# A change to a kernel

A Trainium2 kernel in Tile. Each change is traced through the code before it is run; then its result is given, and at the end why.

## The inputs

From the reference program:

~~~python
D_MODEL = 1024
BATCH = 1
SEQ = 256
DEPTH = 1
HEAD_DIM = 64
MOBA_HEADS = 8
MOBA_BLOCK = 256
MOBA_TOPK = 3
MOBA_Q_CHUNK = 8
DSA_HEADS = 8
DSA_TOPK = 256
DSA_Q_CHUNK = 16
IDX_HEADS = 8
IDX_DIM = 64
MEM_LEN = 256
X_HEADS = 4
X_HEAD_DIM = 128
ROPE_THETA = 10000.0
RMS_EPS = 1e-6
N_BRANCH = 3
MOBA_W = MOBA_HEADS * HEAD_DIM
DSA_W = DSA_HEADS * HEAD_DIM
X_W = X_HEADS * X_HEAD_DIM
IN_SIZES = (MOBA_W, MOBA_W, MOBA_W, MOBA_W, DSA_W, DSA_W, DSA_W, DSA_W,
            IDX_HEADS * IDX_DIM, IDX_DIM, IDX_HEADS, X_W, X_W, N_BRANCH * D_MODEL)
IN_WIDTH = 4 * MOBA_W + 4 * DSA_W + IDX_HEADS * IDX_DIM + IDX_DIM + IDX_HEADS + 2 * X_W + N_BRANCH * D_MODEL
kernel_name = 'hybrid_moba_dsa_xattn_gated_block'
NEG_INF = -jnp.inf
_drawn_inputs = setup_inputs
def setup_inputs(seed: int = 0) -> dict:
    key = jax.random.key(seed)
    ks = jax.random.split(key, 12)
    f32 = jnp.float32
    nrm = lambda k, shape, s: jax.random.normal(k, shape, f32) * s
    return {
        'x': nrm(ks[0], (BATCH, SEQ, D_MODEL), 1.0),
        'mem': nrm(ks[1], (BATCH, MEM_LEN, D_MODEL), 1.0),
        'g_in': 1.0 + nrm(ks[2], (DEPTH, D_MODEL), 0.02),
        'w_in': nrm(ks[3], (DEPTH, D_MODEL, IN_WIDTH), D_MODEL ** -0.5),
        'b_merge': nrm(ks[4], (DEPTH, N_BRANCH * D_MODEL), 0.1),
        'g_mem': 1.0 + nrm(ks[5], (DEPTH, D_MODEL), 0.02),
        'w_mem_kv': nrm(ks[6], (DEPTH, D_MODEL, 2 * X_W), D_MODEL ** -0.5),
        'w_up_moba': nrm(ks[7], (DEPTH, MOBA_W, D_MODEL), MOBA_W ** -0.5),
        'w_up_dsa': nrm(ks[8], (DEPTH, DSA_W, D_MODEL), DSA_W ** -0.5),
        'w_up_cross': nrm(ks[9], (DEPTH, X_W, D_MODEL), X_W ** -0.5),
        'w_out': nrm(ks[10], (DEPTH, D_MODEL, D_MODEL), D_MODEL ** -0.5),
        'g_final': 1.0 + nrm(ks[11], (D_MODEL,), 0.02),
    }
def setup_inputs(seed=0):
    import zlib
    import numpy as np
    out = dict(_drawn_inputs(seed))
    spreads = {}
    factors = {'g_in': 5.924, 'b_merge': 8.0, 'g_mem': 8.0, 'g_final': 2.828}
    for name, (base, spread) in spreads.items():
        noise = np.random.default_rng([zlib.crc32(name.encode()), seed]).standard_normal(out[name].shape)
        drawn = base * np.exp(spread * noise) if base else spread * noise
        out[name] = __import__('jax').numpy.asarray(drawn.astype(out[name].dtype))
    for name, factor in factors.items():
        out[name] = (out[name] * factor).astype(out[name].dtype)
    return out
~~~

## The kernel

This version passes the check below.

~~~python
from collections import defaultdict
from contextlib import ExitStack
import concourse.bass as bass
import concourse.tile as tile
from concourse import mybir
from concourse._compat import with_exitstack
F32 = mybir.dt.float32
F32R = mybir.dt.float32r
AF = mybir.ActivationFunctionType
OP = mybir.AluOpType
AX = mybir.AxisListType
P = 128
S = 256
D = 1024
NK = D // P
NH = 8
HD = 64
XH = 4
TOPK = 64
EPS = 1e-6
NEG = -1e30
TAKEN = -3e38
IN_BLOCKS = [
    ("i0", [(4096, 256), (4672, 8)]),
    ("i1", [(4352, 256), (4608, 64)]),
    ("mq0", [(0, 256)]),
    ("mq1", [(256, 256)]),
    ("mk0", [(512, 256)]),
    ("mk1", [(768, 256)]),
    ("mv", [(1024, 512)]),
    ("dq0", [(2048, 256)]),
    ("dq1", [(2304, 256)]),
    ("dk0", [(2560, 256)]),
    ("dk1", [(2816, 256)]),
    ("dv", [(3072, 512)]),
    ("xq0", [(4680, 256)]),
    ("xq1", [(4936, 256)]),
    ("mg0", [(1536, 256)]),
    ("mg1", [(1792, 256)]),
    ("dg0", [(3584, 256)]),
    ("dg1", [(3840, 256)]),
    ("xg0", [(5192, 256)]),
    ("xg1", [(5448, 256)]),
] + [(f"l{b}{c}", [(5704 + 1024 * b + 256 * c, 256)]) for b in range(3) for c in range(4)]
SPLIT_AHEAD = 3
LOAD_AHEAD = 6
WRAW = 4
WARM = 9
HALVED = 3
POOL_SINES = ("mq", "mk", "dq")
POOL_SUMS = ("mk",)
CROSS = 2
MSTART = 6.5
XSTART = 1.5
DSTART = 6
STACKS = (("mq", 18, 20), ("mk", 23.5, 25), ("dq", 33, 34.5), ("dk", 35, 36.5))
def block_places(blocks, nk):
    places, at = {}, 0
    for name, parts in blocks:
        n = sum(c for _, c in parts)
        places[name] = (at, n)
        at += P * nk * n
    return places
class Steps:
    def __init__(self):
        self.steps = []
        self.side = defaultdict(list)
        self.first = {}
        self.end = {}
    def add(self, load, mm):
        self.steps.append((load, mm))
    def at(self, step, fn, *args):
        self.side[step].append((fn, args))
@with_exitstack
def hybrid_layer_kernel(
    ctx: ExitStack,
    tc: tile.TileContext,
    x: bass.AP,
    xT: bass.AP,
    memT: bass.AP,
    x0g: bass.AP,
    w_in: bass.AP,
    w_kv: bass.AP,
    w_up: bass.AP,
    w_out: bass.AP,
    g_final: bass.AP,
    consts: bass.AP,
    out: bass.AP,
):
    nc = tc.nc
    const = ctx.enter_context(tc.tile_pool(name="const", bufs=1))
    raws = ctx.enter_context(tc.tile_pool(name="raws", bufs=4))
    ws = ctx.enter_context(tc.tile_pool(name="ws", bufs=SPLIT_AHEAD + 2))
    work = ctx.enter_context(tc.tile_pool(name="work", bufs=2))
    keep = ctx.enter_context(tc.tile_pool(name="keep", bufs=1))
    psum = ctx.enter_context(tc.tile_pool(name="psum", bufs=1, space=bass.MemoryType.PSUM))
    ctx.enter_context(tc.manual_schedule(engines={mybir.EngineType.PE, mybir.EngineType.Pool}))
    in_places = block_places(IN_BLOCKS, NK)
    plan = Steps()
    at = plan.at
    def k4(nm, dt=F32):
        return keep.tile([P, 4, S], dt, name=nm, tag="t4", bufs=7)
    def v4(nm):
        return keep.tile([P, 4, S], F32, name=nm, tag="v4", bufs=2)
    cst = const.tile([P, 512], F32, name="cst")
    x_first = const.tile([P, S + 2 * NK + 24], F32, name="x_first")
    ones = const.tile([P, P], F32, name="ones")
    eps_t = const.tile([P, 1], F32, name="eps_t")
    tab = const.tile([P, 2, P], F32, name="tab")
    tabT = const.tile([P, 2, S], F32, name="tabT")
    bias_c = const.tile([P, 3 * P], F32, name="bias_c")
    iw = const.tile([P, 2, NH], F32, name="iw")
    rB = const.tile([P, S], F32, name="rB")
    mB = const.tile([P, S], F32, name="mB")
    xs_rstd = const.tile([P, 2], F32, name="xs_rstd")
    ident_r = const.tile([P, P], F32R, name="ident_r")
    x_rstd = const.tile([P, 2], F32, name="x_rstd")
    m_rstd = const.tile([P, 2], F32, name="m_rstd")
    tab0 = cst[:, 0:256].rearrange("p (t c) -> p t c", t=2)
    ident = cst[:, 256:384]
    causal = cst[:, 384:512]
    acts = {}
    def load_act(src_t, gcol, nm, pair):
        if pair == 0:
            acts[nm, "raw"] = raws.tile([P, NK, S], F32, name=f"{nm}T", tag="xr", bufs=1)
            acts[nm] = [
                keep.tile([P, NK, S], F32R, name=f"{nm}{p}", tag=f"{nm}{p}") for p in ("hi", "lo")
            ]
        hi, lo = acts[nm]
        raw = acts[nm, "raw"][:, 2 * pair : 2 * pair + 2, :]
        if nm == "x" and pair == 0:
            nc.sync.dma_start(x_first, x0g)
            load_weights(0, 0)
            nc.sync.dma_start(raw[:, 1, :], src_t[:, 1, :])
            load_weights(0, 1)
        else:
            nc.sync.dma_start(raw, src_t[:, 2 * pair : 2 * pair + 2, :])
        return lambda: split_act(raw, hi, lo, gcol, pair, nm)
    def split_act(raw, hi, lo, gcol, pair, nm):
        for j in range(2):
            k = 2 * pair + j
            g = x_first[:, S + gcol + k : S + gcol + k + 1]
            src = x_first[:, 0:S] if nm == "x" and k == 0 else raw[:, j, :]
            nc.scalar.activation(hi[:, k, :], src, AF.Copy, scale=g)
            nc.vector.scalar_tensor_tensor(
                lo[:, k, :], src, g, hi[:, k, :].bitcast(F32),
                op0=OP.mult, op1=OP.subtract,
            )
        square_sum(raw, nm, pair)
    def square_sum(raw, nm, pair):
        if pair == 0:
            acts[nm, "sq"] = work.tile([P, 2, S], F32, name=f"{nm}sq", tag="pt")
            for j in range(2):
                src = x_first[:, 0:S] if nm == "x" and j == 0 else raw[:, j, :]
                nc.gpsimd.tensor_tensor(acts[nm, "sq"][:, j, :], src, src, op=OP.mult)
        else:
            sq = work.tile([P, 2, S], F32, name=f"{nm}sq{pair}", tag="gate", bufs=3)
            nc.gpsimd.tensor_tensor(sq, raw, raw, op=OP.mult)
            nc.gpsimd.tensor_tensor(acts[nm, "sq"], acts[nm, "sq"], sq, op=OP.add)
        if pair == 3:
            sq = acts[nm, "sq"]
            nc.gpsimd.tensor_tensor(sq[:, 0, :], sq[:, 0, :], sq[:, 1, :], op=OP.add)
    def row_sums(nm):
        ps = psum.tile([P, 512], F32, name=f"{nm}ss", tag="sc", bufs=2)
        for t in range(2):
            nc.tensor.matmul(
                ps[:, t : t + 1], acts[nm, "sq"][:, 0, t * P : (t + 1) * P], ones[:, 0:1],
                start=True, stop=True,
            )
        return ps[:, 0:2]
    def rsqrt(r, ss, nm):
        v, sd, e = (work.tile([P, 2], F32, name=f"{nm}n{i}", tag=f"n{i}") for i in range(3))
        nc.vector.tensor_scalar(v, ss, 1.0 / D, EPS, op0=OP.mult, op1=OP.add)
        nc.scalar.activation(sd, v, AF.Sqrt)
        nc.vector.reciprocal(r, sd)
        nc.vector.tensor_tensor(e, r, r, op=OP.mult)
        nc.vector.tensor_tensor(e, e, v, op=OP.mult)
        nc.vector.tensor_scalar(e, e, -0.5, 1.5, op0=OP.mult, op1=OP.add)
        nc.vector.tensor_tensor(r, r, e, op=OP.mult)
    loaded, halves = {}, {}
    def load_weights(s, j=None):
        src, off, nk_all, n, k0, nk = plan.steps[s][0]
        if not j:
            loaded[s] = raws.tile([P, nk, n], F32, name=f"w{s}r", tag="wraw", bufs=WRAW)
        a, b = (0, nk) if j is None else (j, j + 1)
        v = bass.AP(
            tensor=src.tensor, offset=src.offset + off + (k0 + a) * n,
            ap=[[nk_all * n, P], [1, (b - a) * n]],
        )
        nc.sync.dma_start(loaded[s][:, a:b, :].rearrange("p k n -> p (k n)"), v)
    def split_weights(s):
        raw = loaded.pop(s)
        shape = list(raw.shape)
        hi = ws.tile(shape, F32R, name=f"w{s}h", tag="whi")
        lo = ws.tile(shape, F32R, name=f"w{s}l", tag="wlo")
        part = 1 if s < HALVED else shape[1]
        for j in range(0, shape[1], part):
            ks = slice(j, j + part)
            nc.scalar.copy(hi[:, ks, :], raw[:, ks, :])
            nc.vector.tensor_sub(lo[:, ks, :], raw[:, ks, :], hi[:, ks, :].bitcast(F32))
        halves[s] = (hi, lo)
    def product(ps, a, b, first, last):
        (ah, al), (bh, bl) = a, b
        nc.tensor.matmul(ps, ah, bh, start=first, stop=False)
        nc.tensor.matmul(ps, ah, bl, start=False, stop=False)
        nc.tensor.matmul(ps, al, bh, start=False, stop=last)
    accs = {}
    def acc_tiles(nm):
        accs[nm] = [psum.tile([P, 512], F32, name=f"{nm}ps{t}", tag="mm", bufs=4) for t in range(2)]
    def gemm(nm, act, src, place, nk=NK):
        off, n = place
        plan.first[nm] = len(plan.steps)
        for k0 in range(0, nk, 2):
            def mm(w, half, k0=k0):
                if k0 + half == 0:
                    acc_tiles(nm)
                a = act()
                for kk in (half,):
                    k = k0 + kk
                    for t in range(2):
                        tok = slice(t * P, (t + 1) * P)
                        product(
                            accs[nm][t][:, :n], (a[0](k, tok), a[1](k, tok)),
                            (w[0][:, kk, :], w[1][:, kk, :]), k == 0, k == nk - 1,
                        )
            plan.add((src, off, nk, n, k0, 2), mm)
        plan.end[nm] = len(plan.steps)
    def gemm_t(nm, act, src, place, nk=NK):
        off, n = place
        plan.first[nm] = len(plan.steps)
        for k0 in range(0, nk, 4):
            def mm(w, half, k0=k0):
                if k0 + half == 0:
                    acc_tiles(nm)
                a = act()
                for kk in (2 * half, 2 * half + 1):
                    k = k0 + kk
                    for f in range(2):
                        cols = slice(f * P, (f + 1) * P)
                        product(
                            accs[nm][f][:, :S], (w[0][:, kk, cols], w[1][:, kk, cols]),
                            (a[0](k, slice(0, S)), a[1](k, slice(0, S))), k == 0, k == nk - 1,
                        )
            plan.add((src, off, nk, n, k0, 4), mm)
        plan.end[nm] = len(plan.steps)
    def blocks_of(pair):
        return [lambda k, c, p=p: p[:, k, c] for p in pair]
    def act_x():
        return blocks_of(acts["x"])
    def act_m():
        return blocks_of(acts["e"])
    gated_y, u_split = {}, {}
    def gemm_x(*names):
        for nm in names:
            form = gemm if nm in ("i0", "i1", "mv", "dv") else gemm_t
            form(nm, act_x, w_in, in_places[nm])
    gemm_x("mv", "mq0", "mq1", "i0", "i1", "mk0", "mk1", "dq0", "dq1", "dk0", "dk1", "dv")
    for hf in range(2):
        gemm_t(f"xk{hf}", act_m, w_kv, (P * NK * 256 * hf, 256))
    gemm("xv", act_m, w_kv, (P * NK * 512, 512))
    for nm in ("xq", "mg", "dg", "xg"):
        for hf in range(2):
            gemm_t(f"{nm}{hf}", act_x, w_in, in_places[f"{nm}{hf}"])
    def logit(b, c):
        gemm_t(f"l{b}{c}", act_x, w_in, in_places[f"l{b}{c}"])
    def up(b, c):
        gemm_t(
            f"u{b}{c}", lambda: blocks_of(gated_y[b]), w_up, ((4 * b + c) * P * 4 * 256, 256), 4
        )
    for c in range(4):
        logit(0, c)
        logit(1, c)
        up(0, c)
        logit(2, c)
        up(1, c)
        up(2, c)
    end = plan.end
    def rope(z, nh, t, r, nm):
        w = nh * HD
        t1 = work.tile([P, 512], F32, name=f"{nm}t1", tag="t1")
        t2 = work.tile([P, 512], F32, name=f"{nm}t2", tag="t2")
        c = tab[:, t, 0:HD].unsqueeze(1).to_broadcast([P, nh, HD])
        s = tab[:, t, HD : 2 * HD].rearrange("p (a d) -> p a d", a=2)
        s = s.unsqueeze(1).to_broadcast([P, nh, 2, HD // 2])
        z3 = z.rearrange("p (h d) -> p h d", h=nh)
        sw = bass.AP(
            tensor=z.tensor, offset=z.offset + HD // 2,
            ap=[list(z.ap[0]), [HD, nh], [-(HD // 2), 2], [1, HD // 2]],
        )
        nc.vector.tensor_tensor(t1[:, :w].rearrange("p (h d) -> p h d", h=nh), z3, c, op=OP.mult)
        nc.vector.tensor_tensor(
            t2[:, :w].rearrange("p (h a d) -> p h a d", h=nh, a=2), sw, s, op=OP.mult
        )
        nc.gpsimd.tensor_tensor(r, t1[:, :w], t2[:, :w], op=OP.add)
    def nat_tile(nm):
        return work.tile([P, 512], F32, name=nm, tag="nat", bufs=3)
    idx = {}
    def idx_evac0():
        for t in range(2):
            idx["nat", t] = nat_tile(f"iq{t}")
            z = accs["i0"][t]
            rope(z[:, 0:256], 4, t, idx["nat", t][:, 0:256], f"i0{t}")
            nc.vector.tensor_scalar(
                iw[:, t, :], z[:, 256:264], x_rstd[:, t : t + 1], float(NH**-0.5),
                op0=OP.mult, op1=OP.mult,
            )
    def idx_evac1():
        for t in range(2):
            z = accs["i1"][t]
            rope(z[:, 0:256], 4, t, idx["nat", t][:, 256:512], f"i1{t}")
            ik = work.tile([P, HD], F32, name=f"ik{t}", tag="ik")
            rope(z[:, 256:320], 1, t, ik, f"ik{t}")
            qs = idx["qs", t] = k4(f"iqs{t}", F32R).rearrange("p a b -> p (a b)").rearrange(
                "p (h d) -> p h d", h=NH
            )
            ks = work.tile([P, 2, P], F32R, name=f"iks{t}", tag="ms")
            q3 = idx["nat", t].rearrange("p (h d) -> p h d", h=NH)
            nc.scalar.copy(qs[:, :, 0:HD], q3)
            nc.vector.tensor_sub(qs[:, :, HD:P], q3, qs[:, :, 0:HD].bitcast(F32))
            nc.scalar.copy(ks[:, 0, 0:HD], ik)
            nc.vector.tensor_sub(ks[:, 0, HD:P], ik, ks[:, 0, 0:HD].bitcast(F32))
            nc.gpsimd.tensor_copy(ks[:, 1, 0:HD], ks[:, 0, HD:P])
            nc.gpsimd.tensor_copy(ks[:, 1, HD:P], ks[:, 0, 0:HD])
            idx["ks", t] = ks
    def idx_transpose(t):
        if t == 0:
            idx["q"] = [k4(f"iqT{j}", F32R) for j in range(2)]
            idx["k"] = keep.tile([P, 2, S], F32R, name="ikT", tag="ikT")
            for nm in ("sel", "acc", "wk"):
                idx[nm] = keep.tile([P, 3 * P], F32, name=nm, tag=nm)
        tok = slice(t * P, (t + 1) * P)
        for j in range(2):
            tp = psum.tile([P, 4, P], F32R, name=f"iqt{t}{j}", tag=("tp", "y")[j], bufs=1)
            for g in range(4):
                nc.tensor.transpose(tp[:, g, :], idx["qs", t][:, 4 * j + g, :], ident_r)
            nc.scalar.copy(idx["q"][j][:, :, tok], tp)
        tp = psum.tile([P, 2, S], F32R, name=f"ikt{t}", tag="sc", bufs=2)
        for j in range(2):
            nc.tensor.transpose(tp[:, j, 0:P], idx["ks", t][:, j, :], ident_r)
        nc.vector.tensor_copy(idx["k"][:, :, tok], tp[:, :, 0:P])
    PARTS = ((0, slice(0, P)), (1, slice(P, 3 * P)))
    def scores(ps, nm, hd):
        own = slice(HD * (hd % 2), HD * (hd % 2) + HD)
        qs, ks, kl = big[nm + "q", "s"], big[nm + "k", "s"], big[nm + "k", "l"]
        for q0, c, n in ((0, 0, P), (P, P, S)):
            o, q = ps[:, c : c + n], slice(q0, q0 + P)
            nc.tensor.matmul(o, qs[:, hd, q], ks[:, hd, 0:n], start=True, stop=False)
            nc.tensor.matmul(o, qs[own, hd, q], kl[own, hd // 2, 0:n], start=False, stop=True)
    def idx_head(g):
        lg = psum.tile([P, 512], F32, name=f"lg{g}", tag="sc", bufs=2)
        q = idx["q"][g // 4][:, g % 4, :]
        for q0, q1, c, n in ((0, P, 0, P), (P, S, P, S)):
            for j in range(2):
                nc.tensor.matmul(
                    lg[:, c : c + n], q[:, q0:q1], idx["k"][:, j, 0:n], start=j == 0, stop=j == 1
                )
        rl = work.tile([P, 3 * P], F32, name=f"rl{g}", tag="ms")
        nc.scalar.activation(rl, lg[:, : 3 * P], AF.Relu, scale=HD**-0.5)
        acc = idx["acc"]
        for t, c in PARTS:
            nc.vector.scalar_tensor_tensor(
                acc[:, c], rl[:, c], iw[:, t, g : g + 1], (bias_c if g == 0 else acc)[:, c],
                op0=OP.mult, op1=OP.add,
            )
    def idx_round(r):
        src, wk = idx["acc" if r == 0 else "wk"], idx["wk"]
        m8 = [work.tile([P, 8], F32, name=f"m8_{r}{t}", tag="m8", bufs=4) for t in range(2)]
        for t, c in PARTS:
            nc.vector.max(m8[t], src[:, c])
        for t, c in PARTS:
            nc.vector.match_replace(
                out=wk[:, c], in_to_replace=m8[t], in_values=src[:, c], imm_value=TAKEN
            )
    def idx_select():
        sel = idx["sel"]
        nc.vector.tensor_scalar(sel, idx["wk"], TAKEN / 2, NEG, op0=OP.is_gt, op1=OP.mult)
        nc.vector.tensor_add(sel, sel, bias_c)
    big = {}
    def qk_evac(nm, hf):
        if hf == 0:
            big[nm] = k4(f"{nm}T")
        for f in range(2):
            nc.scalar.copy(big[nm][:, 2 * hf + f, :], accs[f"{nm}{hf}"][f][:, :S])
    def qk_swap(nm):
        sw = work.tile([P, 4, S], F32, name=f"{nm}sw", tag="sw", bufs=1)
        for p in range(0, P, 32):
            nc.sync.dma_start(sw[p : p + 32], big[nm][p ^ 32 : (p ^ 32) + 32])
        big[nm, "sw"] = sw
    def qk_rope(nm):
        q, sw = big[nm], big[nm, "sw"]
        cos, sin = (tabT[:, j, :].unsqueeze(1).to_broadcast([P, 4, S]) for j in range(2))
        engine = nc.gpsimd if nm in POOL_SINES else nc.vector
        engine.tensor_tensor(sw, sw, sin, op=OP.mult)
        nc.vector.tensor_tensor(q, q, cos, op=OP.mult)
    def qk_sum(nm):
        q = big[nm]
        adder = nc.gpsimd if nm in POOL_SUMS else nc.vector
        adder.tensor_tensor(q, q, big.pop((nm, "sw")), op=OP.add)
    def qk_stack(nm):
        y2 = raws.tile([P, NH, S], F32, name=f"{nm}y2", tag="xr", bufs=1)
        heads = y2.rearrange("p (b e) s -> p b e s", e=2)
        for e in range(2):
            for p in range(2):
                nc.sync.dma_start(
                    heads[HD * p : HD * p + HD, :, e, :], big[nm][HD * e : HD * e + HD]
                )
        big[nm, "y2"] = y2
    def q_halves(nm):
        y2 = big.pop((nm, "y2")).rearrange("p (b e) s -> p b e s", e=2)
        big[nm, "s"] = keep.tile([P, NH, S], F32R, name=f"{nm}s", tag="qs")
        qs = big[nm, "s"].rearrange("p (b e) s -> p b e s", e=2)
        for e in range(2):
            nc.scalar.copy(qs[:, :, e, :], y2[:, :, e, :])
            low = slice(HD * (1 - e), HD * (1 - e) + HD)
            nc.vector.tensor_sub(
                qs[low, :, e, :], y2[low, :, e, :], qs[low, :, e, :].bitcast(F32)
            )
    def k_halves(nm):
        y2 = big.pop((nm, "y2")).rearrange("p (b e) s -> p b e s", e=2)
        big[nm, "s"] = keep.tile([P, NH, S], F32R, name=f"{nm}s", tag="ks")
        big[nm, "l"] = k4(f"{nm}l", F32R)
        ks = big[nm, "s"].rearrange("p (b e) s -> p b e s", e=2)
        for e in range(2):
            nc.scalar.copy(ks[:, :, e, :], y2[:, :, e, :])
            own = slice(HD * e, HD * e + HD)
            nc.vector.tensor_sub(
                big[nm, "l"][own], y2[own, :, e, :], ks[own, :, e, :].bitcast(F32)
            )
    def xk_evac(hf):
        if hf == 0:
            big["xk"] = (k4("xkh", F32R), k4("xkl", F32R))
        for f in range(2):
            kh, kl = (p[:, 2 * hf + f, :] for p in big["xk"])
            sk = work.tile([P, 512], F32, name=f"xk{hf}{f}", tag="nat", bufs=3)
            nc.vector.tensor_tensor(sk[:, 0:S], accs[f"xk{hf}"][f][:, :S], mB, op=OP.mult)
            nc.scalar.copy(kh, sk[:, 0:S])
            nc.vector.tensor_sub(kl, sk[:, 0:S], kh.bitcast(F32))
    def xq_evac(hf):
        if hf == 0:
            big["xq"] = keep.tile([P, 2, 4, S], F32R, name="xqT", tag="elo")
        for f in range(2):
            z = accs[f"xq{hf}"][f][:, :S]
            qh, ql = (big["xq"][:, p, 2 * hf + f, :] for p in range(2))
            nc.scalar.copy(qh, z)
            nc.vector.tensor_sub(ql, z, qh.bitcast(F32))
    def xv_evac():
        big["xv"] = [
            k4(nm, F32R).rearrange("p a b -> p (a b)").rearrange("p (t d) -> p t d", t=2)
            for nm in ("xvh", "xvl")
        ]
        for t in range(2):
            z, r = accs["xv"][t], m_rstd[:, t : t + 1]
            vh, vl = (p[:, t, :] for p in big["xv"])
            nc.scalar.activation(vh, z, AF.Copy, scale=r)
            nc.vector.scalar_tensor_tensor(
                vl, z, r, vh.bitcast(F32), op0=OP.mult, op1=OP.subtract
            )
    def v_evac(nm, rstd):
        big[nm] = v4(f"{nm}N").rearrange("p a b -> p (a b)").rearrange("p (t d) -> p t d", t=2)
        for t in range(2):
            nc.scalar.activation(big[nm][:, t, :], accs[nm][t], AF.Copy, scale=rstd[:, t : t + 1])
    prs = {}
    def self_scores(nm, hd, bias):
        sc = psum.tile([P, 512], F32, name=f"{nm}sc{hd}", tag="sc", bufs=2)
        scores(sc, nm, hd)
        ms = work.tile([P, 3 * P], F32, name=f"{nm}ms{hd}", tag="ms")
        st = work.tile([P, 6], F32, name=f"{nm}st{hd}", tag="st", bufs=4)
        pr = work.tile([P, 4 * P], F32, name=f"{nm}pr{hd}", tag="pr", bufs=4)
        for t, c in PARTS:
            nc.vector.tensor_tensor_reduce(
                out=ms[:, c], in0=sc[:, c], in1=bias()[:, c], op0=OP.add, op1=OP.min,
                scale=-(HD**-0.5), scalar=3e38, accum_out=st[:, t : t + 1],
            )
            nc.scalar.activation(
                pr[:, c], ms[:, c], AF.Exp, bias=st[:, t : t + 1], scale=-1.0,
                accum_out=st[:, 2 + t : 3 + t],
            )
        prs[nm, hd] = (pr, st)
    def self_scale(nm, hd):
        pr, st = prs[nm, hd]
        nc.vector.reciprocal(st[:, 4:6], st[:, 2:4])
        for t, c in PARTS:
            nc.gpsimd.tensor_scalar_mul(pr[:, c], pr[:, c], st[:, 4 + t : 5 + t])
    def self_transpose(nm, hd):
        pr, _ = prs[nm, hd]
        tp = psum.tile([P, 512], F32, name=f"{nm}pt{hd}", tag="tp", bufs=1)
        for q in range(3):
            nc.tensor.transpose(tp[:, q * P : (q + 1) * P], pr[:, q * P : (q + 1) * P], ident)
        pt = work.tile([P, 4 * P], F32, name=f"{nm}ps{hd}", tag="pt")
        nc.scalar.copy(pt[:, 0 : 3 * P], tp[:, 0 : 3 * P])
        prs[nm, hd] = pt
    def self_values(nm, hd):
        pt, v = prs.pop((nm, hd)), big[nm + "v"]
        b, r0 = hd // 2, HD * (hd % 2)
        if hd == 0:
            big[nm + "y"] = k4(f"{nm}yT")
        if hd % 2 == 0:
            big[nm + "ya"] = psum.tile([P, 512], F32, name=f"{nm}ya{b}", tag="y", bufs=1)
        ya = big[nm + "ya"]
        vc = slice(hd * HD, (hd + 1) * HD)
        nc.tensor.matmul(ya[r0 : r0 + HD, 0:S], v[:, 0, vc], pt[:, 0:S], start=True, stop=False)
        nc.tensor.matmul(
            ya[r0 : r0 + HD, P:S], v[:, 1, vc], pt[:, S : 3 * P], start=False, stop=True
        )
        if hd % 2:
            nc.vector.tensor_copy(big[nm + "y"][:, b, :], ya[:, 0:S])
    def cross_scores(hd):
        sc = psum.tile([P, 2, S], F32, name=f"xsc{hd}", tag="sc", bufs=2)
        kT = [p[:, hd, :] for p in big["xk"]]
        for t in range(2):
            tok = slice(t * P, (t + 1) * P)
            product(sc[:, t, :], [big["xq"][:, p, hd, tok] for p in range(2)], kT, True, True)
        st = work.tile([P, 6], F32, name=f"xst{hd}", tag="st", bufs=4)
        nc.vector.tensor_reduce(st[:, 0:2], sc, axis=AX.X, op=OP.max, negate=True)
        nc.vector.tensor_tensor(st[:, 0:2], st[:, 0:2], xs_rstd, op=OP.mult)
        pr = work.tile([P, 4 * P], F32, name=f"xpr{hd}", tag="pr", bufs=4)
        pr3 = pr.rearrange("p (t c) -> p t c", t=2)
        for t in range(2):
            big["last_exp"] = nc.scalar.activation(
                pr3[:, t, :], sc[:, t, :], AF.Exp, bias=st[:, t : t + 1],
                scale=xs_rstd[:, t : t + 1], accum_out=st[:, 2 + t : 3 + t],
            )
        prs["x", hd] = (pr3, st)
    def cross_scale(hd):
        pr, st = prs["x", hd]
        nc.vector.reciprocal(st[:, 4:6], st[:, 2:4])
        for t in range(2):
            nc.gpsimd.tensor_scalar_mul(pr[:, t, :], pr[:, t, :], st[:, 4 + t : 5 + t])
    def cross_transpose(hd):
        pr, _ = prs["x", hd]
        tp = psum.tile([P, 512], F32, name=f"xpt{hd}", tag="tp", bufs=1)
        for k in range(2):
            for t in range(2):
                c = k * S + t * P
                nc.tensor.transpose(tp[:, c : c + P], pr[:, t, k * P : (k + 1) * P], ident)
        ph = work.tile([P, 2, S], F32R, name=f"xph{hd}", tag="pt")
        pl = work.tile([P, 2, S], F32R, name=f"xpl{hd}", tag="gate", bufs=3)
        tp3 = tp.rearrange("p (k c) -> p k c", k=2)
        nc.scalar.copy(ph, tp3)
        nc.vector.tensor_sub(pl, tp3, ph.bitcast(F32))
        prs["x", hd] = (ph, pl)
    def cross_values(hd):
        pt = prs.pop(("x", hd))
        if hd == 0:
            big["xy"] = v4("yxT")
        ya = psum.tile([P, 512], F32, name=f"xya{hd}", tag="y", bufs=1)
        fs = slice(hd * P, (hd + 1) * P)
        for k in range(2):
            product(
                ya[:, 0:S], [p[:, k, fs] for p in big["xv"]], [p[:, k, :] for p in pt],
                k == 0, k == 1,
            )
        nc.vector.tensor_copy(big["xy"][:, hd, :], ya[:, 0:S])
    def gate_norm(nm, hf):
        zn = work.tile([P, 2, S], F32, name=f"{nm}zn{hf}", tag="nat", bufs=3)
        for f in range(2):
            nc.vector.tensor_tensor(zn[:, f, :], accs[f"{nm}{hf}"][f][:, :S], rB, op=OP.mult)
        big[nm, hf] = zn
    def gate_apply(nm, b, hf, yT):
        if hf == 0:
            gated_y[b] = (k4(f"{nm}yh", F32R), k4(f"{nm}yl", F32R))
        yh, yl = gated_y[b]
        zn = big.pop((nm, hf))
        fs = slice(2 * hf, 2 * hf + 2)
        sg = work.tile([P, 2, S], F32, name=f"{nm}sg{hf}", tag="t2")
        with tc.issue_after(big["last_exp"].ins):
            nc.scalar.activation(sg, zn, AF.Sigmoid)
        nc.gpsimd.tensor_tensor(zn, zn, big[yT][:, fs, :], op=OP.mult)
        nc.vector.tensor_tensor(sg, sg, zn, op=OP.mult)
        nc.scalar.copy(yh[:, fs, :], sg)
        nc.vector.tensor_sub(yl[:, fs, :], sg, yh[:, fs, :].bitcast(F32))
    gts = {}
    def logit_evac(b, c):
        z = accs[f"l{b}{c}"]
        gt = work.tile([P, 2, S], F32, name=f"gt{b}{c}", tag="gate", bufs=3)
        for f in range(2):
            j = S + 2 * NK + 8 * b + 2 * c + f
            nc.vector.tensor_tensor(gt[:, f, :], z[f][:, :S], rB, op=OP.mult)
            nc.scalar.activation(gt[:, f, :], gt[:, f, :], AF.Sigmoid, bias=x_first[:, j : j + 1])
        gts[b, c] = gt
        if (b, c) == (2, 3):
            nc.scalar.activation(ss[:, 7:8], gt[:, 1, 0:1], AF.Sqrt)
    def up_evac(b, c):
        gt, z = gts.pop((b, c)), accs[f"u{b}{c}"]
        if (b, c) == (0, 0):
            big["u"] = keep.tile([P, NK, S], F32, name="u", tag="ehi")
        u = big["u"][:, 2 * c : 2 * c + 2, :]
        for f in range(2):
            dst = u if b == 0 else gt
            nc.vector.tensor_tensor(dst[:, f, :], z[f][:, :S], gt[:, f, :], op=OP.mult)
        if b:
            adder = nc.vector if (b, c) == (2, 3) else nc.gpsimd
            adder.tensor_tensor(u, u, gt, op=OP.add)
    def u_halves(c):
        us = k4(f"us{c}", F32R)
        u = big["u"][:, 2 * c : 2 * c + 2, :]
        nc.scalar.copy(us[:, 0:2, :], u)
        nc.vector.tensor_sub(us[:, 2:4, :], u, us[:, 0:2, :].bitcast(F32))
        u_split[c] = us
    ss = const.tile([P, 8], F32, name="ss")
    def load_tail():
        big["gf"] = gf = work.tile([P, D], F32, name="gf", tag="sw", bufs=1)
        nc.sync.dma_start(
            gf, bass.AP(tensor=g_final.tensor, offset=g_final.offset, ap=[[0, P], [1, D]])
        )
        big["xn"] = keep.tile([P, 2, D], F32, name="xn", tag="elo")
        for t in range(2):
            nc.sync.dma_start(big["xn"][:, t, :], x[t * P : (t + 1) * P, :])
    def out_acc(c, t, lo, hi):
        if lo and ("o", c, t) not in accs:
            accs["o", c, t] = psum.tile([P, 512], F32, name=f"o{c}{t}h", tag="sc", bufs=2)
        return accs["o", c, t][:, 0 : hi - lo] if lo else accs[f"o{c}"][t][:, lo:hi]
    def out_piece(c, t, q, w, lo, hi):
        us = u_split[q]
        tok = slice(t * P, (t + 1) * P)
        for kk in range(2):
            product(
                out_acc(c, t, lo, hi), (us[:, kk, tok], us[:, 2 + kk, tok]),
                (w[0][:, kk, lo:hi], w[1][:, kk, lo:hi]),
                q + kk == 0, (q, kk) == (3, 1),
            )
    def out_evac(c, t, lo, hi, col):
        xs = big["xn"][:, t, c * 512 + lo : c * 512 + hi]
        nc.vector.tensor_add(xs, out_acc(c, t, lo, hi), xs)
        junk = work.tile([P, 512], F32, name=f"junk{t}{c}{lo}", tag="t1")
        nc.scalar.activation(
            junk[:, 0 : hi - lo], xs, AF.Square, accum_out=ss[:, 4 * t + col : 4 * t + col + 1]
        )
        if c == 0:
            nc.gpsimd.tensor_tensor(xs, xs, big["gf"][:, 0:512], op=OP.mult)
    def out_partial(t, n):
        part = ss[:, 4 * t + 3 : 4 * t + 4]
        nc.vector.tensor_reduce(part, ss[:, 4 * t : 4 * t + n], axis=AX.X, op=OP.add)
        nc.vector.tensor_scalar(part, part, 1.0 / D, EPS, op0=OP.mult, op1=OP.add)
    def out_norm(t, n):
        fs = work.tile([P, 2], F32, name=f"fs{t}", tag="fs")
        nc.scalar.activation(
            fs[:, 1:2], ss[:, 4 * t + n : 4 * t + n + 1], AF.Sqrt,
            bias=ss[:, 4 * t + 3 : 4 * t + 4], scale=1.0 / D,
        )
        nc.vector.reciprocal(fs[:, 0:1], fs[:, 1:2])
        rows = out[t * P : (t + 1) * P, :]
        x0, x1 = (big["xn"][:, t, c * 512 : (c + 1) * 512] for c in range(2))
        nc.scalar.activation(x0, x0, AF.Copy, scale=fs[:, 0:1])
        nc.vector.scalar_tensor_tensor(
            x1, x1, fs[:, 0:1], big["gf"][:, 512:1024], op0=OP.mult, op1=OP.mult
        )
        nc.scalar.dma_start(rows[:, 0:512], x0)
        nc.sync.dma_start(rows[:, 512:1024], x1)
    def out_place(c, q):
        return (w_out, c * P * NK * 512, NK, 512, 2 * q, 2)
    for c in range(2):
        for q in range(2):
            def mm(w, half, c=c, q=q):
                if q + half == 0:
                    acc_tiles(f"o{c}")
                for lo, hi in ((0, 256), (256, 512)) if (c, half) == (1, 1) else ((0, 512),):
                    out_piece(c, half, q, w, lo, hi)
            plan.add(out_place(c, q), mm)
    tail_w = {}
    for c in range(2):
        for q in range(2, 4):
            def mm(w, half, c=c, q=q):
                if half:
                    return
                tail_w[c, q] = w
                out_piece(c, 0, q, w, 0, 512)
                if q == 3:
                    out_evac(c, 0, 0, 512, c)
                    if c == 0:
                        out_partial(0, 1)
                if (c, q) != (1, 3):
                    return
                out_norm(0, 1)
                for lo, hi, cc, col in ((0, 512, 0, 0), (0, 256, 1, 1), (256, 512, 1, 2)):
                    for q2 in range(2, 4):
                        out_piece(cc, 1, q2, tail_w[cc, q2], lo, hi)
                    out_evac(cc, 1, lo, hi, col)
                    if col == 1:
                        out_partial(1, 2)
                out_norm(1, 2)
            plan.add(out_place(c, q), mm)
    at(end["i0"], idx_evac0)
    at(end["i1"], idx_evac1)
    for t in range(2):
        at(end["i1"] + 2 + t, idx_transpose, t)
    s0 = end["i1"] + 4
    for g in range(NH):
        at(s0 + g / 2, idx_head, g)
    for r in range(TOPK // 8):
        at(s0 + NH // 2 + r, idx_round, r)
    at(s0 + NH // 2 + TOPK // 8, idx_select)
    for nm in ("mq", "mk", "dq", "dk"):
        for hf in range(2):
            at(end[f"{nm}{hf}"], qk_evac, nm, hf)
        at(end[f"{nm}1"] + 0.5, qk_swap, nm)
        at(end[f"{nm}1"] + 1.5, qk_rope, nm)
        at(end[f"{nm}1"] + 2.5, qk_sum, nm)
    for nm, s0, s1 in STACKS:
        at(s0, qk_stack, nm)
        at(s1, q_halves if nm[1] == "q" else k_halves, nm)
    at(end["mv"] + 0.5, v_evac, "mv", x_rstd)
    at(end["dv"], v_evac, "dv", x_rstd)
    def attend(nm, start, bias):
        for hd in range(NH):
            at(start + hd, self_scores, nm, hd, bias)
            at(start + hd + 1, self_scale, nm, hd)
            at(start + hd + 3, self_transpose, nm, hd)
            at(start + hd + 4.5, self_values, nm, hd)
    attend("m", end["mk1"] + MSTART, lambda: bias_c)
    attend("d", end["dv"] + DSTART, lambda: idx["sel"])
    def start_stats():
        rsqrt(x_rstd, row_sums("x"), "x")
        nc.vector.tensor_scalar_mul(xs_rstd, x_rstd, float(P**-0.5))
        nc.vector.tensor_copy(ident_r, ident)
        for t in range(2):
            nc.vector.tensor_scalar_mul(tab[:, t, :], tab0[:, t, :], x_rstd[:, t : t + 1])
    def make_bias():
        nc.gpsimd.memset(bias_c[:, P : 2 * P], 0.0)
        nc.gpsimd.tensor_copy(bias_c[:, 0:P], causal)
        nc.gpsimd.tensor_copy(bias_c[:, 2 * P : 3 * P], causal)
    def rstd_rows(rstd, dst, nm):
        tp = psum.tile([P, 512], F32, name=f"{nm}t", tag="sc", bufs=2)
        for t in range(2):
            nc.tensor.transpose(
                tp[:, t * P : (t + 1) * P], rstd[:, t : t + 1].to_broadcast([P, P]), ident
            )
        nc.vector.tensor_copy(dst, tp[:, 0:S])
    at(end["mv"], start_stats)
    at(end["i0"], make_bias)
    at(end["mv"] + 2, rstd_rows, x_rstd, rB, "rB")
    at(
        end["mv"] + 2.5, nc.vector.tensor_tensor, tabT, tabT,
        rB.unsqueeze(1).to_broadcast([P, 2, S]), OP.mult,
    )
    mem_split = {}
    def mem_load(pair):
        mem_split[pair] = load_act(memT, NK, "e", pair)
    for pair in range(4):
        at(plan.first["mq0"] - 2 + pair, mem_load, pair)
        at(plan.first["mq0"] + pair, lambda p=pair: mem_split[p]())
    def mem_stats():
        rsqrt(m_rstd, row_sums("e"), "e")
    at(plan.first["i0"] + 2.5, mem_stats)
    at(plan.first["i0"] + 6.5, rstd_rows, m_rstd, mB, "mB")
    for hf in range(2):
        at(end[f"xk{hf}"], xk_evac, hf)
        at(end[f"xq{hf}"], xq_evac, hf)
    at(end["xv"], xv_evac)
    s0 = end["xq1"] + XSTART
    for hd in range(XH):
        h0 = s0 + CROSS * hd
        at(h0, cross_scores, hd)
        at(h0 + 1, cross_scale, hd)
        at(h0 + 3, cross_transpose, hd)
        at(h0 + 5.5, cross_values, hd)
    for b, nm in enumerate(("mg", "dg", "xg")):
        for hf in range(2):
            e = end[f"{nm}{hf}"]
            at(e, gate_norm, nm, hf)
            at(max(e + 1, s0 + CROSS * (XH - 1) + 1.5 + 2 * b + hf), gate_apply, nm, b, hf, nm[0] + "y")
        for c in range(4):
            at(end[f"l{b}{c}"], logit_evac, b, c)
            at(end[f"u{b}{c}"], up_evac, b, c)
    for c in range(4):
        at(end[f"u2{c}"] + 0.5, u_halves, c)
    at(end["u01"], load_tail)
    nc.vector.memset(ones, 1.0)
    nc.vector.memset(eps_t, EPS)
    nc.scalar.copy(ss[:, 3:4], eps_t)
    n = len(plan.steps)
    warm = psum.tile([P, 512], F32, name="warm", tag="tp", bufs=1)
    for _ in range(WARM):
        nc.tensor.matmul(warm[:, 0:P], ones, ones, start=True, stop=True)
    first = []
    for p in range(4):
        first.append(load_act(xT, 0, "x", p))
        if 0 < p < HALVED:
            load_weights(p, 0)
            load_weights(p, 1)
        elif p:
            load_weights(p)
    nc.sync.dma_start(cst, consts[:, 0:512])
    nc.sync.dma_start(tabT.rearrange("p t c -> p (t c)"), consts[:, 512:1024])
    for s in range(4, LOAD_AHEAD):
        load_weights(s)
    for s in range(-SPLIT_AHEAD, n):
        if 0 <= s + SPLIT_AHEAD < 4:
            p = s + SPLIT_AHEAD
            first[p]()
        for fn, args in plan.side.pop(s, []):
            fn(*args)
        if LOAD_AHEAD <= s + LOAD_AHEAD < n:
            load_weights(s + LOAD_AHEAD)
        if s + SPLIT_AHEAD < n:
            split_weights(s + SPLIT_AHEAD)
        if s >= 0:
            w = halves.pop(s)
            plan.steps[s][1](w, 0)
            for fn, args in plan.side.pop(s + 0.5, []):
                fn(*args)
            plan.steps[s][1](w, 1)
    assert not plan.side
def kernel(x, mem, g_in, w_in, b_merge, g_mem, w_mem_kv, w_up_moba, w_up_dsa, w_up_cross, w_out,
           g_final):
    import numpy as np
    import concourse.bacc as bacc
    from concourse.bass_utils import run_bass_kernel_spmd
    def rows(w):
        return np.asarray(w).reshape(-1, P, w.shape[-1]).transpose(1, 0, 2)
    def blocks(w, parts):
        r = rows(w)
        return [
            np.concatenate([r[:, :, a : a + n] for a, n in p], axis=2).reshape(-1) for p in parts
        ]
    quarters = [[(256 * c, 256)] for c in range(4)]
    halves = [[(0, 512)], [(512, 512)]]
    inv = np.power(10000.0, -np.arange(32) * (2.0 / 64))
    ang = np.arange(S)[:, None] * inv[None, :]
    cos, sin = np.cos(ang), np.sin(ang)
    tab = np.concatenate([cos, cos, -sin, sin], axis=1).astype(np.float32)
    consts = np.zeros((P, 1024), np.float32)
    consts[:, 0:256] = tab.reshape(2, P, P).transpose(1, 0, 2).reshape(P, 256)
    half = np.tile(np.concatenate([-sin.T, sin.T]), (2, 1))
    consts[:, 512:1024] = np.concatenate([np.tile(cos.T, (4, 1)), half], axis=1)
    consts[:, 256:384] = np.eye(P, dtype=np.float32)
    consts[:, 384:512] = np.where(np.arange(P)[None, :] > np.arange(P)[:, None], NEG, 0.0)
    x0, m0 = np.asarray(x)[0], np.asarray(mem)[0]
    arrays = {
        "x": x0,
        "xT": rows(x0.T),
        "memT": rows(m0.T),
        "x0g": np.concatenate(
            [x0.T[0:P], np.asarray(g_in)[0].reshape(NK, P).T, np.asarray(g_mem)[0].reshape(NK, P).T,
             np.asarray(b_merge)[0].reshape(3 * NK, P).T],
            axis=1,
        ),
        "w_in": np.concatenate(blocks(np.asarray(w_in)[0], [p for _, p in IN_BLOCKS])),
        "w_kv": np.concatenate(
            blocks(np.asarray(w_mem_kv)[0], [[(0, 256)], [(256, 256)], [(512, 512)]])
        ),
        "w_up": np.concatenate(
            [b for w in (w_up_moba, w_up_dsa, w_up_cross) for b in blocks(np.asarray(w)[0], quarters)]
        ),
        "w_out": np.concatenate(blocks(np.asarray(w_out)[0], halves)),
        "g_final": np.asarray(g_final),
        "consts": consts,
    }
    arrays = {n: np.ascontiguousarray(a) for n, a in arrays.items()}
    nc = bacc.Bacc("TRN2", target_bir_lowering=False, num_devices=1)
    args = [
        nc.dram_tensor(n, a.shape, mybir.dt.from_np(a.dtype), kind="ExternalInput").ap()
        for n, a in arrays.items()
    ]
    args.append(nc.dram_tensor("out", (S, D), F32, kind="ExternalOutput").ap())
    with tile.TileContext(nc) as tc:
        hybrid_layer_kernel(tc, *args)
    r = run_bass_kernel_spmd(nc, [arrays], core_ids=[0])
    return r.results[0]["out"].reshape(1, S, D)
~~~

## The check

Each version is built for the chip and then run in the instruction-level simulator with its race detector on. The run must end, and the outputs must be finite and agree with the reference within bounds. A version can fail by a data race, a semaphore race, a deadlock, NaN or inf, wrong values, a read of memory that it has not written, or a refusal by the build. The simulator fills memory that was never written with NaN and refuses most reads of bytes that still belong to an earlier tile. Tile gives a tile its slot at its first write; tiles of one tag take their slots in the order in which the code first writes them, while other ready work may be reordered; a deadlock over slots is found when the kernel is built.

## Change 1, to the kernel above

~~~diff
--- before.py
+++ after.py
@@ -42,18 +42,19 @@
     ("xg0", [(5192, 256)]),
     ("xg1", [(5448, 256)]),
 ] + [(f"l{b}{c}", [(5704 + 1024 * b + 256 * c, 256)]) for b in range(3) for c in range(4)]
+OPENING = ("mv", "mq0", "mq1")
 SPLIT_AHEAD = 3
 LOAD_AHEAD = 6
 WRAW = 4
 WARM = 9
-HALVED = 3
+HALVED = 1
 POOL_SINES = ("mq", "mk", "dq")
 POOL_SUMS = ("mk",)
 CROSS = 2
 MSTART = 6.5
 XSTART = 1.5
 DSTART = 6
-STACKS = (("mq", 18, 20), ("mk", 23.5, 25), ("dq", 33, 34.5), ("dk", 35, 36.5))
+STACKS = (("mq", 22, 24), ("mk", 27.5, 29), ("dq", 37, 38.5), ("dk", 39, 40.5))
 def block_places(blocks, nk):
     places, at = {}, 0
     for name, parts in blocks:
@@ -206,7 +207,10 @@
         nc.tensor.matmul(ps, al, bh, start=False, stop=last)
     accs = {}
     def acc_tiles(nm):
-        accs[nm] = [psum.tile([P, 512], F32, name=f"{nm}ps{t}", tag="mm", bufs=4) for t in range(2)]
+        tag, bufs = ("sc", 2) if nm == "mq1" else ("mm", 4)
+        accs[nm] = [
+            psum.tile([P, 512], F32, name=f"{nm}ps{t}", tag=tag, bufs=bufs) for t in range(2)
+        ]
     def gemm(nm, act, src, place, nk=NK):
         off, n = place
         plan.first[nm] = len(plan.steps)
@@ -225,15 +229,15 @@
                         )
             plan.add((src, off, nk, n, k0, 2), mm)
         plan.end[nm] = len(plan.steps)
-    def gemm_t(nm, act, src, place, nk=NK):
+    def gemm_t(nm, act, src, place, nk=NK, deep=4):
         off, n = place
         plan.first[nm] = len(plan.steps)
-        for k0 in range(0, nk, 4):
+        for k0 in range(0, nk, deep):
             def mm(w, half, k0=k0):
                 if k0 + half == 0:
                     acc_tiles(nm)
                 a = act()
-                for kk in (2 * half, 2 * half + 1):
+                for kk in range(deep // 2 * half, deep // 2 * (half + 1)):
                     k = k0 + kk
                     for f in range(2):
                         cols = slice(f * P, (f + 1) * P)
@@ -241,7 +245,7 @@
                             accs[nm][f][:, :S], (w[0][:, kk, cols], w[1][:, kk, cols]),
                             (a[0](k, slice(0, S)), a[1](k, slice(0, S))), k == 0, k == nk - 1,
                         )
-            plan.add((src, off, nk, n, k0, 4), mm)
+            plan.add((src, off, nk, n, k0, deep), mm)
         plan.end[nm] = len(plan.steps)
     def blocks_of(pair):
         return [lambda k, c, p=p: p[:, k, c] for p in pair]
@@ -254,7 +258,13 @@
         for nm in names:
             form = gemm if nm in ("i0", "i1", "mv", "dv") else gemm_t
             form(nm, act_x, w_in, in_places[nm])
-    gemm_x("mv", "mq0", "mq1", "i0", "i1", "mk0", "mk1", "dq0", "dq1", "dk0", "dk1", "dv")
+    gemm("mv", act_x, w_in, in_places["mv"])
+    for hf in range(2):
+        gemm_t(f"mq{hf}", act_x, w_in, in_places[f"mq{hf}"], deep=2)
+    plan.steps = [plan.steps[4 * b + r] for r in range(4) for b in range(3)]
+    for b, nm in enumerate(OPENING):
+        plan.first[nm], plan.end[nm] = b, 10 + b
+    gemm_x("i0", "i1", "mk0", "mk1", "dq0", "dq1", "dk0", "dk1", "dv")
     for hf in range(2):
         gemm_t(f"xk{hf}", act_m, w_kv, (P * NK * 256 * hf, 256))
     gemm("xv", act_m, w_kv, (P * NK * 512, 512))
@@ -726,7 +736,7 @@
                 tp[:, t * P : (t + 1) * P], rstd[:, t : t + 1].to_broadcast([P, P]), ident
             )
         nc.vector.tensor_copy(dst, tp[:, 0:S])
-    at(end["mv"], start_stats)
+    at(end["mv"] - 1, start_stats)
     at(end["i0"], make_bias)
     at(end["mv"] + 2, rstd_rows, x_rstd, rB, "rB")
     at(
@@ -737,12 +747,12 @@
     def mem_load(pair):
         mem_split[pair] = load_act(memT, NK, "e", pair)
     for pair in range(4):
-        at(plan.first["mq0"] - 2 + pair, mem_load, pair)
-        at(plan.first["mq0"] + pair, lambda p=pair: mem_split[p]())
+        at(plan.first["i0"] - 2 + pair, mem_load, pair)
+        at(plan.first["i0"] + pair, lambda p=pair: mem_split[p]())
     def mem_stats():
         rsqrt(m_rstd, row_sums("e"), "e")
-    at(plan.first["i0"] + 2.5, mem_stats)
-    at(plan.first["i0"] + 6.5, rstd_rows, m_rstd, mB, "mB")
+    at(plan.first["i1"] + 2.5, mem_stats)
+    at(plan.first["i1"] + 5.5, rstd_rows, m_rstd, mB, "mB")
     for hf in range(2):
         at(end[f"xk{hf}"], xk_evac, hf)
         at(end[f"xq{hf}"], xq_evac, hf)
@@ -773,21 +783,18 @@
     for _ in range(WARM):
         nc.tensor.matmul(warm[:, 0:P], ones, ones, start=True, stop=True)
     first = []
-    for p in range(4):
-        first.append(load_act(xT, 0, "x", p))
-        if 0 < p < HALVED:
-            load_weights(p, 0)
-            load_weights(p, 1)
-        elif p:
-            load_weights(p)
-    nc.sync.dma_start(cst, consts[:, 0:512])
-    nc.sync.dma_start(tabT.rearrange("p t c -> p (t c)"), consts[:, 512:1024])
-    for s in range(4, LOAD_AHEAD):
+    first.append(load_act(xT, 0, "x", 0))
+    for s in range(1, LOAD_AHEAD):
         load_weights(s)
+        if s in (2, 3, 5):
+            first.append(load_act(xT, 0, "x", len(first)))
     for s in range(-SPLIT_AHEAD, n):
-        if 0 <= s + SPLIT_AHEAD < 4:
-            p = s + SPLIT_AHEAD
+        p, rest = divmod(s + SPLIT_AHEAD, len(OPENING))
+        if p < 4 and not rest:
             first[p]()
+        if s == 2:
+            nc.sync.dma_start(cst, consts[:, 0:512])
+            nc.sync.dma_start(tabT.rearrange("p t c -> p (t c)"), consts[:, 512:1024])
         for fn, args in plan.side.pop(s, []):
             fn(*args)
         if LOAD_AHEAD <= s + LOAD_AHEAD < n:
~~~

### Trace

1. The hunks, in order.
- Constants: `OPENING` is new, `HALVED` goes from 3 to 1, and every `STACKS` time moves by 4.
- `acc_tiles`: "mq1" takes PSUM tag "sc" (bufs 2) in place of "mm" (bufs 4).
- `gemm_t`: a `deep` argument sets the k-blocks per step.
- Plan: mv, mq0 and mq1 are built with 4 steps each, interleaved, and their `first`/`end` are rewritten.
- `start_stats` moves to `end["mv"] - 1`. `row_sums` is not edited and still uses tag "sc".
- Memory loads and statistics are re-anchored on i0 and i1.
- Prologue: loads are reordered, x splits run every third step, and the `cst` and `tabT` DMAs are issued at s == 2.

2. Plan arithmetic. mv has nk=8 in pairs, so 4 steps; mq0 and mq1 with `deep=2` also have 4 each. The list `plan.steps[4 * b + r]` with r outer gives mv k0=0, mq0 k0=0, mq1 k0=0, mv k0=2, and so on. Step 9 is mv k0=6, step 10 is mq0 k0=6, step 11 is mq1 k0=6. The line `plan.first[nm], plan.end[nm] = b, 10 + b` gives ends 10, 11, 12, which match. Then i0 is 12-15, i1 16-19, mk0 20-21, mk1 22-23, dq 24-27, dk 28-31, dv 32-35. Every later end moves by 4, which agrees with the constant shift in `STACKS`.

3. `deep=2` in the matmul loop. `range(deep // 2 * half, deep // 2 * (half + 1))` is kk=0 for half 0 and kk=1 for half 1. With k0=0,2,4,6 this gives k=0..7 once each; start is at k==0 and stop at k==7. For `deep=4` it gives (0,1) and (2,3), as before. Weight tiles are [P, 2, 256], so kk and cols stay inside. This closes.

4. Weight and x order. `wraw` has 4 slots. Loads 0-3 take them, load 4 waits for split 0 and load 5 for split 1. Does x data queue behind a load that needs it? Pair 1 is loaded after weight 2, pair 2 after weight 3, pair 3 after weight 5. Splits 0 and 1 run at s=-3 and s=-2 and need only weights 0 and 1, which sit earlier on the queue. So load 5 and then pair 3 get through. `divmod(s + 3, 3)` splits pair p at s=-3, 0, 3, 6. x k-block 2 is first used at step 3, whose side work runs first; pair 2 is used at step 6, pair 3 at step 9. Pair 3 is split at s=6. No cycle here.

5. PSUM banks. Tags: "mm" 4, "sc" 2, "tp" 1, "y" 1, which is 8 banks, the whole of PSUM by the Trainium skill's PSUM page. mv takes two "mm" slots at step 0, mq0 takes the other two at step 1, and mq1 takes both "sc" slots at step 2. `mm(w, half)` of mq1 calls `acc_tiles` when `k0 + half == 0`, and the first matmuls to f=0 and f=1 write both tiles in that step. Two slots, two live tiles: "sc" is full.

6. When do the mq1 tiles end? Their readers are in `qk_evac`: `nc.scalar.copy(big[nm][:, 2 * hf + f, :], accs[f"{nm}{hf}"][f][:, :S])`, placed at `end["mq1"]` = 12. Each copy needs its whole accumulation group, whose last matmuls are mq1 k0=6 at step 11. So neither slot of "sc" can be released before the tensor engine has executed step 11.

7. Who else asks for "sc" between steps 2 and 12? `at(end["mv"] - 1, start_stats)` is step 9. `start_stats` begins with `rsqrt(x_rstd, row_sums("x"), "x")`, and `row_sums` does `psum.tile([P, 512], F32, name=f"{nm}ss", tag="sc", bufs=2)` and then `nc.tensor.matmul(ps[:, t : t + 1], ...)`. That matmul is the tile's first write and needs an "sc" slot at step 9. It is the third tile of the tag, after mq1ps0 and mq1ps1, so it must take one of theirs.

8. Could the tensor engine pass it by? `ctx.enter_context(tc.manual_schedule(engines={mybir.EngineType.PE, mybir.EngineType.Pool}))` names PE, so its instructions keep the order of the code. In the loop, `plan.side.pop(s, [])` runs before `plan.steps[s][1](w, 0)`, so the row-sum matmuls precede the matmuls of steps 9, 10 and 11 on PE. The wait therefore runs in a ring: the xss matmul waits for the release of an mq1 tile; the release waits for the `qk_evac` copy; the copy waits for mq1's step 11 matmuls; those stand behind the xss matmul on PE. Nothing outside the ring can free a slot: the `scalar.copy` cannot run early because it reads finished sums.

9. Is there a way out through timing of `start_stats`? At the old place, the end of mv, the accumulators of mq0 and mq1 were in "mm" and "sc" was empty. Now even step 10 would sit before mq1's last step; the chosen step 9 is earlier still. `rstd_rows` for rB, also "sc", is at `end["mv"] + 2` = 12, after mq1's step 11 matmuls on PE, so that one only waits for the copies. The ring is specific to `row_sums("x")`.

10. The remaining places. `ident` and `tab0` are read in `start_stats` at 9 and `cst` is loaded at s=2, before them in code. `tabT` is scaled at 12.5 and read by `qk_rope("mq")` at `end["mq1"] + 1.5` = 13.5, after it. `mem_load` runs at 10-13; the "xr" slot (bufs 1) is released by x's split and squares of s=6. `mem_split` runs at 12-15, and `row_sums("e")` at 16 + 2.5 = 18.5 finds the square sums done. mB's rows at 21.5 precede `xk_evac` at 38. `mq` stacking at 22 follows its sum at 14.5 and the e splits at 15; `mk` stacking at 27.5 follows its sum at 26.5; `dq` stacking at 37 follows 30.5 and `dk` at 39 follows 34.5. m's scores run from 24 + 6.5 = 30.5 to 37.5, and `q_halves("dq")`, which reuses "qs", is at 38.5. These close.

11. `HALVED = 1`. `split_weights` halves only s=0, and `load_weights(0, 0)` and `load_weights(0, 1)` inside `load_act` load both parts. Weights 1 and 2 are now loaded whole with j=None; the `if not j` line allocates once. This closes.

12. Weighing. The operands and index ranges hold up, and no unordered access was found. The single fault found is the slot ring at step 9, which holds on any timing because PE follows code order and tiles of "sc" are first written in code order. The forecast is that the build finds a cycle over the "sc" slots: row sums of x waiting on mq1's accumulators, whose closing matmuls are queued behind them.

Verdict before the run: it deadlocks (chance of passing: 4 in 100).

### Result

The version deadlocked.

~~~text
DeadlockException: Deadlock detected!
Tile xss_337 (needed by I-338, InstMatmult from kernel.py::167) is waiting for a slot of tag 'sc' of pool 'psum' (bufs=2); all of that tag's slots are held by mq1ps0_200, mq1ps1_201.
Tile w14h_403 (needed by I-405, InstTensorCopy from kernel.py::200) is waiting for a slot of tag 'whi' of pool 'ws' (bufs=5); all of that tag's slots are held by w10h_303, w11h_321, w12h_356, w13h_378, w9h_285.
Tile w18r_433 (needed by I-434, InstDMACopy from kernel.py::191) is waiting for a slot of tag 'wraw' of pool 'raws' (bufs=4); all of that tag's slots are held by w14r_319, w15r_354, w16r_376, w17r_401.
If the tiles on a line above must be live at the same time, raise bufs= for their tag or give some of them another tag.
  line 863, in kernel: with tile.TileContext(nc) as tc:
~~~

## Trying a fix

Step 7 found this fault, and step 8 closed its ring: `xss_337` is the `row_sums` tile, while `mq1ps0_200` and `mq1ps1_201` hold both 'sc' slots. A repair must give the sums another bank; "y" is unused until `idx_transpose` at 22, so `start_stats` can stay early.

~~~diff
--- before.py
+++ after.py
@@ -163,5 +163,5 @@
             nc.gpsimd.tensor_tensor(sq[:, 0, :], sq[:, 0, :], sq[:, 1, :], op=OP.add)
     def row_sums(nm):
-        ps = psum.tile([P, 512], F32, name=f"{nm}ss", tag="sc", bufs=2)
+        ps = psum.tile([P, 512], F32, name=f"{nm}ss", tag="y", bufs=1)
         for t in range(2):
             nc.tensor.matmul(
~~~

The x sums at step 9 become the first tile of "y", so they wait for no accumulator. The e sums at 18.5 reuse that slot after x's `rsqrt` has read it, and `idx_transpose` takes it at 22. PSUM stays at eight banks. The w14h and w18r waits should clear with the ring. The remaining risk is a second fault hidden by the failed build, since the shifted memory loads and stacks were never run. Chance of passing: 90 in 100.

The patched version passed the check.

The pass confirms that the 'sc' ring is gone and that no second fault was hidden behind it in the check; the patched version was not run on a chip. The patch cures the fault: `row_sums` gets a bank that no accumulator holds when the sums are written, at 9 and at 18.5. The early `start_stats` and the interleaving stay. `idx_transpose` now shares "y" with the sums. By the same reading "tp", used before `idx_transpose` only by `warm`, would serve as well. The word "must" above is too strong: the x sums could also stand at step 12, behind mq1's closing matmuls, if `v_evac` of "mv", which reads `x_rstd` at 10.5, moved behind them. The move to step 12 was not run.

## Why change 1 failed

The deciding rule comes from the code's order together with Tile's slot rule: on an engine under `manual_schedule`, a first write to a full tag must not stand ahead of instructions on that engine when no slot of the tag can be released without them.

In the first kernel `start_stats` was placed at step 4, before mq1 had begun, and mq1 used "mm", so the row sums found "sc" free.

On a chip. The build stops while the instructions are being ordered, so no program exists and nothing reaches a chip.

The trace in hindsight. The trace's forecast of a deadlock was right, and steps 7 and 8 decided it. Step 8 inferred the fixed PE order from `manual_schedule`; the result bears it out.

Step 9 is false in one sentence. It says that at the old place "the accumulators of mq0 and mq1 were in "mm"". There `start_stats` was at step 4, before mq0 (steps 4-5) and mq1 (steps 6-7) began, so neither had a tile yet; "sc" was indeed empty.

The other numbers recount: ends 10, 11, 12; 4+2+1+1 = 8 banks; mB at 21.5 before 38. The pass of the patched version supports the closings of steps 2 to 4, 10 and 11 under the check, taken together and not one by one.

To carry over. When accumulators move to another PSUM tag and steps are interleaved, list every first write to that tag between the accumulators' first write and their evacuation. With PE in code order, a PE first write to a full tag there deadlocks the build when the release of every slot needs matmuls that stand behind it.
